# A change to a kernel

A Trainium2 kernel in raw Bass. Each change is traced through the code before it is run; then its result is given, and at the end why.

## The inputs

From the reference program:

~~~python
D_MODEL = 1024
BATCH = 1
SEQ = 1024
DEPTH = 2
N_A_LAYERS = DEPTH // 2
N_B_LAYERS = DEPTH - N_A_LAYERS
CHUNK = 128
GMLP_WIDTH = 2 * D_MODEL
GMLP_GROUPS = 8
N_HEADS = 16
HEAD_DIM = D_MODEL // N_HEADS
D_FF = 4 * D_MODEL
Q_BLOCK = 128
MOD_INIT = 0.5
EPS = 1e-6
kernel_name = "yoco_gmlp_stickbreaking_hybrid"
_drawn_inputs = setup_inputs
def setup_inputs(seed: int = 0) -> dict:
    key = jax.random.key(seed)
    ks = jax.random.split(key, 20)
    D = D_MODEL
    W = GMLP_WIDTH
    def nrm(k, shape, s):
        return jax.random.normal(k, shape, jnp.float32) * s
    return {
        "x": nrm(ks[0], (BATCH, SEQ, D), 1.0),
        "c": nrm(ks[1], (BATCH, D), 1.0),
        "mod_w": nrm(ks[2], (DEPTH, D, 6 * D), MOD_INIT * D ** -0.5),
        "mod_b": nrm(ks[3], (DEPTH, 6 * D), 0.02),
        "norm_g": 1.0 + nrm(ks[4], (DEPTH, 2, D), 0.02),
        "mlp_w_up": nrm(ks[5], (DEPTH, D, D_FF), D ** -0.5),
        "mlp_w_down": nrm(ks[6], (DEPTH, D_FF, D), D_FF ** -0.5),
        "a_w_in": nrm(ks[7], (N_A_LAYERS, D, 2 * W), D ** -0.5),
        "a_v_norm_g": 1.0 + nrm(ks[8], (N_A_LAYERS, W), 0.02),
        "a_w_spatial": nrm(ks[9], (N_A_LAYERS, GMLP_GROUPS, CHUNK, CHUNK), CHUNK ** -0.5),
        "a_b_spatial": 1.0 + nrm(ks[10], (N_A_LAYERS, GMLP_GROUPS, CHUNK), 0.02),
        "a_w_out": nrm(ks[11], (N_A_LAYERS, W, D), W ** -0.5),
        "kv_mod_w": nrm(ks[12], (D, 2 * D), MOD_INIT * D ** -0.5),
        "kv_mod_b": nrm(ks[13], (2 * D,), 0.02),
        "kv_norm_g": 1.0 + nrm(ks[14], (D,), 0.02),
        "kv_w": nrm(ks[15], (D, 2 * D), D ** -0.5),
        "k_norm_g": 1.0 + nrm(ks[16], (HEAD_DIM,), 0.02),
        "b_w_q": nrm(ks[17], (N_B_LAYERS, D, D), D ** -0.5),
        "q_norm_g": 1.0 + nrm(ks[18], (N_B_LAYERS, HEAD_DIM), 0.02),
        "b_w_out": nrm(ks[19], (N_B_LAYERS, D, D), D ** -0.5),
    }
def setup_inputs(seed=0):
    import zlib
    import numpy as np
    out = dict(_drawn_inputs(seed))
    spreads = {}
    factors = {'norm_g': 2.775,
     'a_v_norm_g': 8.0,
     'a_b_spatial': 7.583,
     'kv_mod_b': 6.496,
     'kv_norm_g': 8.0,
     'k_norm_g': 8.0,
     'q_norm_g': 8.0}
    for name, (base, spread) in spreads.items():
        noise = np.random.default_rng([zlib.crc32(name.encode()), seed]).standard_normal(out[name].shape)
        drawn = base * np.exp(spread * noise) if base else spread * noise
        out[name] = __import__('jax').numpy.asarray(drawn.astype(out[name].dtype))
    for name, factor in factors.items():
        out[name] = (out[name] * factor).astype(out[name].dtype)
    return out
~~~

## The kernel

This version passes the check below. Parts that the changes do not touch are left out, as marked.

~~~python
import numpy as np
from contextlib import ExitStack
import concourse.bass as bass
from concourse import mybir
F32 = mybir.dt.float32
F32R = mybir.dt.float32r
ACT = mybir.ActivationFunctionType
ALU = mybir.AluOpType
AX = mybir.AxisListType
P = 128
D = 1024
S = 1024
KT = D // P
HALF = S // 2
# ... lines 15 to 17 left out
NCHUNK = S // CHUNK
FF = 4 * D
HEADS = 16
HD = D // HEADS
# ... lines 22 to 30 left out
T_Q = T_K + D // P
T_O = T_Q + D // P
# ... lines 33 to 87 left out
TOKEN_UNITS = HALVED + [(p, c) for p in range(2, 4) for c in range(NCHUNK)]
ADDED = [[1, 2, 3, 4, 5, 6, 7], [1, 2, 3, 5, 6, 7], [1, 2, 3, 5, 6, 7], [2, 3, 4, 5, 6, 7]]
ADD_BASE = [0, 7, 13, 19]
SUMMED = [7, 7, 10, 13, 16, 19, 23, 25]
# ... lines 92 to 101 stand in the diff
          for part in range(1 if b >= 4 else 2)]
LAST_PIECE = [max(s for s, piece in enumerate(PIECES) if piece[0] == k) for k in range(KT)]
# ... lines 104 to 110 stand in the diff
assert len(PIECES) == STEPS
class Count:
    def __init__(self, c, s=0, i=None):
        self.c, self.s, self.i = c, (s if i is not None else 0), i
    def __add__(self, n):
        return Count(self.c + n, self.s, self.i)
    def __sub__(self, n):
        return self + (-n)
    def __mul__(self, n):
        return Count(self.c * n, self.s * n, self.i)
    def __floordiv__(self, n):
        assert self.s % n == 0
        return Count(self.c // n, self.s // n, self.i)
    def __mod__(self, n):
        assert self.s % n == 0
        return self.c % n
    @property
    def v(self):
        if self.i is None or self.s == 0:
            return self.c
        return self.i * self.s + self.c
def build(nc, xT, cT, wt, modw, modb, ng, vg, qkg, spw, spb, out):
    with ExitStack() as ctx:
        sem_names = """
            small_in xa_in xb_in
            m0_in0 m0_in1 m0_in2 m0_in3 m0_in4 m0_in5 m0_in6 m0_in7 raw_in0 raw_in1 mod_in spw_in vg_in x_back
            x_spilled vs_out0 vs_out1 kq_out0 kq_out1 qk_in0 qk_in1 v_in0 v_in1 y_out consts w_hi w_lo
            m0_mul_pool m0_mul_dve mod_mul mod_red mod_mm mod_vec av_done sq_done s_added col_full
# ... lines 139 to 145 stand in the diff
        def at(name, shape, dt, off):
            return nc.alloc_sbuf_tensor_at(name, shape, dt, offset=base + off)
        KB = 1024
        RX, RB, RH, RR, RW, RC = 0, 32 * KB, 96 * KB, 160 * KB, 192 * KB, 200 * KB
        X = at("X", [P, KT, S], F32, RX)
        H_HI = at("H_HI", [P, KT, S], F32R, RH)
        H_LO = at("H_LO", [P, KT, S], F32R, RH + 32 * KB)
        W_HI = at("W_HI", [P, 8, RING * P], F32R, RR)
        W_LO = at("W_LO", [P, 8, RING * P], F32R, RR + 16 * KB)
        RAW = at("RAW", [P, 2, 1024], F32, RW)
        MODRAW = at("MODRAW", [P, 8, P], F32, RC)
        co = [RC + 4 * KB]
# ... lines 158 to 162 left out
        ONES = small("ONES", P)
# ... lines 164 to 168 left out
        CC = small("CC", KT)
        BS = small("BS", GROUPS)
        IDENT = small("IDENT", P)
# ... lines 172 to 191 left out
        UZ_HI = [at(f"UZ_HI{e}", [P, 4, S], F32R, RH + 32 * KB * e) for e in range(2)]
        UZ_LO = [at(f"UZ_LO{e}", [P, 4, S], F32R, RH + 32 * KB * e + 16 * KB) for e in range(2)]
        HID_HI = [at(f"HID_HI{e}", [P, 4, S], F32R, RB + 32 * KB * e) for e in range(2)]
        HID_LO = [at(f"HID_LO{e}", [P, 4, S], F32R, RB + 32 * KB * e + 16 * KB) for e in range(2)]
        MOD0 = at("MOD0", [P, MOD_FIRST, 8, P], F32, RH)
        WS_HI = at("WS_HI", [P, GROUPS, CHUNK], F32R, RX)
        WS_LO = at("WS_LO", [P, GROUPS, CHUNK], F32R, RX + 4 * KB)
        VC_HI = at("VC_HI", [P, 3, W // 2], F32R, RX + 8 * KB)
        VC_LO = at("VC_LO", [P, 3, W // 2], F32R, RX + 20 * KB)
        GBC = at("GBC", [P, W], F32, RX + 24 * KB)
        VSQ = at("VSQ", [P, 2, 2 * P], F32, RX + 8 * KB)
        VSS = at("VSS", [P, NCHUNK, W // P // 2], F32, RX + 10 * KB)
        WS_RAW = at("WS_RAW", [P, GROUPS, CHUNK], F32, RX + 16 * KB)
        KSQ = at("KSQ", [P, S], F32, RB + 32 * KB)
        KRAW = at("KRAW", [P, 2, S], F32, RB + 36 * KB)
        KN = at("KN", [P, S], F32, RB + 44 * KB)
        KOUT = [at("KOUTA", [P, 2, S], F32R, RB + 48 * KB), at("KOUTB", [P, 2, S], F32R, RB + 24 * KB)]
        VST = at("VST", [P, 2, 2, P], F32, RB + 56 * KB)
        BLK = at("BLK", [P, 2], F32, RB + 60 * KB)
        RKR = at("RKR", [P, 2 * KT, HD], F32, RB)
# ... lines 212 to 221 stand in the diff
        OT_HI = at("OT_HI", [P, KT, S], F32R, RB)
        OT_LO = at("OT_LO", [P, KT, S], F32R, RB + 32 * KB)
        PS = ctx.enter_context(nc.psum_tensor("PS", [P, 8, HALF], F32))
        RSP = PS[:, 4:6, :]
        KCOL = PS[:, 7, 0:2 * KT]
        MODPS = PS[:, 6, 0:MODS]
        def acc(slot):
            return PS[:, 2 * slot:2 * slot + 2, :]
        def flat(ap):
            return ap.rearrange("p a b -> p (a b)")
        def strip_scores(k, w):
            return flat(PS[:, BANK[k]:BANK[k] + 2, :])[:, 0:w] if w > HALF else PS[:, BANK[k], 0:w]
        XD = nc.dram_tensor("x_scratch", [P, KT, S], F32).ap()
        VD = nc.dram_tensor("v_scratch", [KT, NCHUNK, P, P], F32).ap()
        QKD = nc.dram_tensor("qk_scratch", [KT, P, 4, S], F32).ap()
# ... lines 237 to 244 left out
        def load_raw(sp, n):
            if n.i is not None or n.c >= 2:
                sp.wait_ge(sem["w_lo"], (n - 1).v)
            sp.dma_start(RAW[:, n % 2, :], wt[n.v]).then_inc(sem[f"raw_in{n % 2}"], 16)
# ... lines 249 to 252 left out
        def cut_hi(act, n):
            act.wait_ge(sem[f"raw_in{n % 2}"], ((n // 2) * 16 + 16).v)
            if n.i is not None or n.c >= RING:
                act.wait_ge(sem["acc_full"], read_before(n).v)
            act.activation(ring_view(W_HI, n), raw_view(n), ACT.Copy).then_inc(sem["w_hi"], 1)
        def cut_lo(dve, n):
            dve.wait_ge(sem["w_hi"], (n + 1).v)
            dve.tensor_tensor(ring_view(W_LO, n), raw_view(n), ring_view(W_HI, n).bitcast(F32),
                              ALU.subtract).then_inc(sem["w_lo"], 1)
# ... lines 262 to 275 left out
        def _(sp):
# ... lines 277 to 310 left out
            sp.wait_ge(sem["sp_z"], 2 * NCHUNK)
            sp.wait_ge(sem["sp_zd"], 2 * NCHUNK)
# ... lines 313 to 315 left out
            def m_tiles(first, stop, ld_mod, i=None, step=0, t_end=TILES):
                for t in range(first, stop):
# ... lines 318 to 320 left out
                    if ld_mod is not None:
# ... lines 322 to 324 left out
            load_raw(sp, Count(T_M0 + 1))
            for j in range(T_M0 - 3, T_M0 + 1):
                load_mod(sp, Count(j))
            for n in range(T_M0 + 2, T_M0 + 5):
                load_raw(sp, Count(n))
            m_tiles(T_M0, T_M0 + 4, None)
            with sp.Fori(0, 2) as i:
# ... lines 332 to 336 left out
            kv_loads = {1: 5, 13: 6, 14: 7, 16: 8, 19: 9, 23: 10, 25: 11, 31: 12}
            for u, (pair, chunk) in enumerate(TOKEN_UNITS):
                if u in kv_loads:
                    load_raw(sp, Count(T_KV_V + kv_loads[u]))
# ... lines 341 to 349 stand in the diff
                sp.dma_start(dst[0:HD], QKD[j.v, r, 0:3]).then_inc(sem[f"qk_in{par}"], 16)
                sp.dma_start(dst[HD:P, 0:2], QKD[j.v, r, 0:2]).then_inc(sem[f"qk_in{par}"], 16)
                sp.dma_start(dst[HD:P, 2:3], QKD[j.v, r, 3:4]).then_inc(sem[f"qk_in{par}"], 16)
            def kq_store(c):
# ... lines 354 to 365 left out
            for c in range(2 * KT + 1):
                for n in KQ_LOADS.get(c, ()):
                    if T_K + n > T_KV_V + 12:
                        load_raw(sp, Count(T_K + n))
# ... lines 370 to 376 left out
                    sp.wait_ge(sem["t_done"], 16 * 4)
                    for par in range(2):
                        load_qk(Count(0), par)
                if c == 2 * KT:
# ... lines 381 to 410 stand in the diff
            with sp.Fori(0, 3) as i:
                m_tiles(T_M1 + 4, T_M1 + 20, None, i, 16)
            m_tiles(T_M1 + 52, T_M1 + 64, None)
            for k in range(KT):
# ... lines 415 to 418 left out
        def _(pool):
            pool.memset(ONES[:], 1.0).then_inc(sem["consts"], 1)
            pool.memset(EPSC[:], EPS).then_inc(sem["consts"], 1)
            pool.memset(IDENT[:], 0.0).then_inc(sem["ident_ok"], 1)
            pool.wait_ge(sem["ident_ok"], 1)
            pool.affine_select(out=IDENT[:], in_=IDENT[:], compare_op=ALU.not_equal, fill=1.0, base=0,
                               pattern=[[-1, P]], channel_multiplier=1).then_inc(sem["ident_ok"], 1)
            cb = CC[:].unsqueeze(2).to_broadcast([P, 8, P])
# ... lines 427 to 430 left out
            def mod_products(first, stop):
                with pool.Fori(first, stop) as i:
# ... lines 433 to 442 left out
            pool.memset(BLK[0:HD, 0:1], 1.0).then_inc(sem["consts"], 1)
            pool.memset(BLK[HD:P, 1:2], 1.0).then_inc(sem["consts"], 1)
            pool.wait_ge(sem["t_done"], 16 * 4)
            pool.memset(NEGF[:], 0.0).then_inc(sem["mask_raw"], 1)
            pool.wait_ge(sem["mask_raw"], 1)
            pool.affine_select(out=NEGF[:], in_=NEGF[:], compare_op=ALU.is_gt, fill=MASKED, base=0,
# ... lines 449 to 470 stand in the diff
            act.wait_ge(sem["consts"], 2)
            def square(s, q, u, src, direct):
                if u is not None:
                    act.wait_ge(sem["acc_free"], freed(u))
                if direct is not None:
# ... lines 476 to 486 left out
            def rms_root(s, half):
                act.wait_ge(sem["col_full"], 2 * s + half + 1)
                act.activation(RSC[:, 4 * half:4 * half + 4], PS[:, 7, 4 * half:4 * half + 4], ACT.Sqrt,
# ... lines 490 to 531 left out
            act.activation(WS_HI[:], WS_RAW[:], ACT.Copy).then_inc(sem["ws_hi"], 1)
# ... lines 533 to 546 left out
            for u in range(2 * NCHUNK):
# ... lines 548 to 557 left out
                z.then_inc(sem["sp_z"], 1)
# ... lines 559 to 568 left out
            def uz_cut(q, j):
                u = turn_unit(q, j)
                act.wait_ge(sem["acc_full"], u + 1)
                act.activation(UZ_HI[q % 2][:, j, :], flat(acc(u % 2)), ACT.Copy).then_inc(sem["uz_hi"], 1)
# ... lines 573 to 635 left out
            for half in range(2):
                act.wait_ge(sem["t_done"], 16 * 2 + 16)
                act.activation(RSB[:, half_of(half)], RSP[:, half, :], ACT.Copy).then_inc(sem["rs_kept"], 1)
# ... lines 639 to 648 left out
            def kq_root(c):
                act.wait_ge(sem["kq_full"], c + 1)
                if c:
                    act.wait_ge(sem["kq_rec"], c)
                act.activation(RK[:], KCOL, ACT.Sqrt, bias=EPSC[:, 0:1], scale=1.0 / HD).then_inc(sem["kq_sqrt"], 1)
            def kq_hi(c):
                if c >= 2:
                    act.wait_ge(sem[f"kq_out{c % 2}"], 32 * (c // 2))
                if c < KT:
                    act.wait_ge(sem["kq_norm"], c + 1)
                    act.activation(KOUT[c % 2][:, 0, :], KN[:], ACT.Copy).then_inc(sem["kq_hi"], 1)
# ... lines 660 to 662 left out
            def kq_period(c):
# ... lines 664 to 669 left out
                for n in KQ_CUTS.get(c, ()):
                    if T_K + n > T_KV_V + 10:
                        cut_hi(act, Count(T_K + n))
# ... lines 673 to 679 left out
            def sig(h, par, k, pair):
                b = STRIPS[k]
                w = (KT - b) * P
                z = strip_scores(k, w)
# ... lines 684 to 726 stand in the diff
                           SCR[:, q:4:2, HALF:S] if q < 2 else None)
                else:
                    half, a = divmod(q - 4, 2)
                    square(3, q, U_O + q, X[:, 4 + 2 * a:6 + 2 * a, half_of(half)], None)
            for j in range(5):
                cut_hi(act, Count(T_O + j + AHEAD))
# ... lines 733 to 740 left out
            cut_hi(act, Count(T_M1))
            cut_hi(act, Count(T_M1 + 1))
            for i in range(4, 8):
                hi_piece(4, i)
            cut_hi(act, Count(T_M1 + 2))
# ... lines 746 to 751 left out
        def _(dve):
# ... lines 753 to 772 left out
            def inverse(s, half):
# ... lines 774 to 778 left out
                dve.tensor_tensor(diag(s, half).rearrange("p (c t) -> p c t", c=4),
                                  IDENT[:].unsqueeze(1).to_broadcast([P, 4, P]),
                                  r.unsqueeze(2).to_broadcast([P, 4, P]), ALU.mult).then_inc(sem["diag_ok"], 1)
# ... lines 782 to 841 left out
            def v_rest(n, u, chunk, pair):
# ... lines 843 to 848 left out
                dve.tensor_reduce(VSS[:, chunk, bass.ds(pair.v, 1)], sq, AX.X, ALU.add).then_inc(sem["v_ss"], 1)
# ... lines 850 to 869 left out
            dve.tensor_tensor(WS_LO[:], WS_RAW[:], WS_HI[:].bitcast(F32), ALU.subtract).then_inc(sem["ws_lo"], 1)
# ... lines 871 to 874 left out
            def sp_cut(u):
# ... lines 876 to 878 left out
                dve.scalar_tensor_tensor(VC_LO[:, u % 3, :], v, RSTDV[:, r:r + 1], VC_HI[:, u % 3, :].bitcast(F32),
                                         ALU.mult, ALU.subtract).then_inc(sem["sp_lo"], 1)
            sp_cut(0)
            sp_cut(1)
            for u in range(2 * NCHUNK):
# ... lines 884 to 893 left out
                z.then_inc(sem["sp_zd"], 1)
            dve.wait_ge(sem["sp_z"], 2 * NCHUNK)
            dve.wait_ge(sem["sp_zd"], 2 * NCHUNK)
# ... lines 897 to 921 left out
            def uz_cut(q, j):
                u = turn_unit(q, j)
                dve.wait_ge(sem["uz_hi"], 4 * q + j + 1)
                dve.tensor_tensor(UZ_LO[q % 2][:, j, :], flat(acc(u % 2)), UZ_HI[q % 2][:, j, :].bitcast(F32),
                                  ALU.subtract).then_inc(sem["acc_free"], 1)
# ... lines 927 to 980 left out
            def hid_lo(hx, u, hi, lo):
                dve.wait_ge(sem["hid_hi"], (hx * 2 + 2).v)
                dve.tensor_tensor(lo, acc(u % 2), hi.bitcast(F32), ALU.subtract).then_inc(sem["acc_free"], 1)
# ... lines 984 to 1055 left out
            for u in range(16, 4 * NCHUNK):
                pair, chunk = divmod(u, NCHUNK)
# ... lines 1058 to 1066 left out
            def kq_inverse(c):
# ... lines 1068 to 1070 left out
                if c < KT:
                    dve.tensor_copy(RKR[:], RK[:].unsqueeze(2).to_broadcast([P, 2 * KT, HD])
                                    ).then_inc(sem["kq_rec"], 1)
# ... lines 1074 to 1079 left out
                dve.tensor_scalar(to, RK[:].rearrange("p (j x) -> p j x", j=2), -HD ** -0.5, None, ALU.mult
                                  ).then_inc(sem["kq_rec"], 1)
# ... lines 1082 to 1118 left out
            dve.tensor_copy(IDR[:], IDENT[:]).then_inc(sem["mask_ok"], 1)
            def stick(h, par, k, first):
                n, b = h * KT + k, STRIPS[k]
                w = (KT - b) * P
                dve.wait_ge(sem["keep_ok"], (n + 1).v)
                if not (first and k < 4):
# ... lines 1125 to 1164 stand in the diff
                    add_squares(3, q, SCR[:, q - 2:4:2, HALF:S])
                else:
                    add_squares(3, q, total(3, (q - 4) // 2))
            for j in range(4):
                cut_lo(dve, Count(T_O + j + AHEAD))
# ... lines 1170 to 1172 left out
            cut_lo(dve, Count(T_O + 4 + AHEAD))
            dve.wait_ge(sem["x_back_hi"], 16)
# ... lines 1175 to 1199 left out
        def _(pe):
# ... lines 1201 to 1204 left out
            def column_sums(s, half):
                pe.wait_ge(sem["s_added"], SUMMED[2 * s + half])
                for c in range(4):
                    to = PS[:, 7, 4 * half + c:4 * half + c + 1]
                    if s == 0:
                        mm = pe.matmul(to, total(0, 0)[:, half, c * P:(c + 1) * P], ONES[:, 0:1], start=True, stop=True)
                    else:
                        for m in range(2):
                            mm = pe.matmul(to, total(s, half)[:, m, c * P:(c + 1) * P], ONES[:, 0:1],
                                           start=(m == 0), stop=(m == 1))
                mm.then_inc(sem["col_full"], 1)
# ... lines 1216 to 1218 left out
            def wide_unit(n, u, m_hi, m_lo, between=None):
# ... lines 1220 to 1222 left out
                for half in range(2):
                    sl = half_of(half)
                    for k in range(8):
                        mm = three(PS[:, 2 * slot + half, :], W_HI[:, k, s * P:(s + 1) * P],
# ... lines 1227 to 1229 left out
                mm.then_inc(sem["acc_full"], 1)
            def quad(n, u, m_hi, m_lo, piece, at_quarter):
                for i in range(4):
# ... lines 1233 to 1239 left out
                    for x, (b, k) in enumerate(turns):
# ... lines 1241 to 1243 left out
                        mm = three(PS[:, 2 * slot + b, :], W_HI[:, k, s * P:(s + 1) * P],
                                   W_LO[:, k, s * P:(s + 1) * P], m_hi[:, k, sl], m_lo[:, k, sl], k == 0, k == 7)
                        if x == 15:
                            mm.then_inc(sem["acc_full"], 1)
                        if x % 4 == 3:
                            at_quarter(i, x // 4)
            def narrow_halved(n, u, m_hi, m_lo, ready, s, jm=None):
                for i in range(8):
# ... lines 1252 to 1256 left out
                    for m in range(2):
                        for k in range(4):
                            if i == 0 and m == 0:
                                ready(k)
                            mm = three(PS[:, 2 * slot + m, :], W_HI[:, 2 * k + m, r * P:(r + 1) * P],
# ... lines 1262 to 1265 left out
                    mm.then_inc(sem["acc_full"], 1)
# ... lines 1267 to 1270 left out
            def narrow_units(n, u, m_hi, m_lo, ready=None):
                s = n % RING
                pe.wait_ge(sem["w_lo"], (n + 1).v)
                for m in range(2):
                    slot = (u + m) % 2
                    pe.wait_ge(sem["acc_free"], freed(u + m - 2).v)
                    for half in range(2):
                        sl = slice(half * HALF, (half + 1) * HALF)
                        for k in range(4):
                            if ready is not None and m == 0 and half == 0:
                                ready(k)
                            mm = three(PS[:, 2 * slot + half, :], W_HI[:, 2 * k + m, s * P:(s + 1) * P],
                                       W_LO[:, 2 * k + m, s * P:(s + 1) * P], m_hi[:, k, sl], m_lo[:, k, sl],
                                       k == 0, k == 3)
                    mm.then_inc(sem["acc_full"], 1)
            def token_unit(n, chunk, slot, piece=None):
                s, sl, dst = n % RING, slice(chunk * CHUNK, (chunk + 1) * CHUNK), PS[:, 2 * slot, 0:2 * P]
                for k in range(8):
# ... lines 1289 to 1293 left out
                    mm = pe.matmul(dst, H_HI[:, k, sl], lo, start=False, stop=(k == 7))
                mm.then_inc(sem["acc_full"], 1)
            pe.wait_ge(sem["consts"], 1)
            for m in MOD_ORDER:
                if m in MOD_PE:
                    pe.wait_ge(sem["small_in"], 80)
                    pe.wait_ge(sem[f"m0_in{m // 2}"], 16)
                    for k in range(KT):
                        mm = pe.matmul(PS[:, 6, m:m + 1], MOD0[:, m, k, :], CC[:, k:k + 1], start=(k == 0),
                                       stop=(k == KT - 1))
                    mm.then_inc(sem["mod_mm"], 1)
# ... lines 1305 to 1315 left out
            for u, (pair, chunk) in enumerate(HALVED):
                pe.wait_ge(sem["w_lo"], 2 * pair + 2)
# ... lines 1318 to 1331 left out
            for u in range(2 * NCHUNK):
# ... lines 1333 to 1337 left out
                else:
                    pe.wait_ge(sem["sp_z"], u - 1)
                    pe.wait_ge(sem["sp_zd"], u - 1)
                for g in range(4):
                    sl = slice(g * 2 * P, (g + 1) * 2 * P)
                    dst = PS[:, 2 * (u % 2) + g // 2, (g % 2) * 2 * P:(g % 2 + 1) * 2 * P]
                    mm = three(dst, WS_HI[:, 4 * half + g, :], WS_LO[:, 4 * half + g, :], VC_HI[:, u % 3, sl],
                               VC_LO[:, u % 3, sl], True, True)
                mm.then_inc(sem["acc_full"], 1)
            pe.wait_ge(sem["sp_z"], 2 * NCHUNK)
            pe.wait_ge(sem["sp_zd"], 2 * NCHUNK)
# ... lines 1349 to 1358 left out
            def uz_turn(q, j):
                u = turn_unit(q, j)
                pe.wait_ge(sem["acc_free"], freed(u - 2))
                for chunk in range(NCHUNK):
                    c = (4 * q + j) * P
                    mm = pe.transpose(PS[:, 2 * (u % 2) + chunk // 4, (chunk % 4) * P:(chunk % 4 + 1) * P],
                                      V[:, (chunk + 4) % 8, c:c + P], IDENT[:])
                mm.then_inc(sem["acc_full"], 1)
# ... lines 1367 to 1398 left out
            def mlp(s, t0, u0, mods, piece):
                quad(Count(t0), Count(u0), H_HI, H_LO, piece, second_half(s))
                with pe.Fori(0, 3) as i:
                    for a in range(2):
                        jm = Count(mods + 8 * a, 16, i) if mods is not None else None
                        up(Count(t0 + 4 + 8 * a, 16, i), Count(u0 + 4 + 12 * a, 24, i), jm)
                        before = Count(u0, 24, i) if a == 0 else Count(u0 + 4, 24, i)
# ... lines 1406 to 1412 left out
            for u, (pair, chunk) in enumerate(TOKEN_UNITS):
                pe.wait_ge(sem["w_lo"], T_KV_V + 2 * pair + 2)
# ... lines 1415 to 1420 left out
            def head_sums(c):
# ... lines 1422 to 1425 left out
                for n in range(KT):
                    mm = pe.matmul(KCOL[:, 2 * n:2 * n + 2], KSQ[:, n * P:(n + 1) * P], BLK[:], start=True, stop=True)
                mm.then_inc(sem["kq_full"], 1)
            def head_roots(c):
                pe.wait_ge(sem["kq_rec"], c + 1)
# ... lines 1431 to 1434 left out
                for n in range(KT):
                    mm = pe.transpose(RSP[:, n // 4, (n % 4) * P:(n % 4 + 1) * P],
                                      flat(RKR[:, 2 * n:2 * n + 2, :]), IDENT[:])
                mm.then_inc(sem["kq_bc"], 1)
# ... lines 1439 to 1453 left out
            def scores(h, par, s, first):
                k, part, w = PIECES[s]
                b = STRIPS[k]
                if s == 0:
                    pe.wait_ge(sem[f"qk_in{par}"], ((h // 2) * 48 + 48).v)
                if part == 0 and not (first and par == 0 and k < 2):
                    before = h * KT + FREED_BY[k] if k >= 2 else (h - 1) * KT + FREED_BY[k]
                    pe.wait_ge(sem["scanned"], (before + 1).v)
                q = QK[:, par, 2, b * P:(b + 1) * P]
                c = b * P + part * HALF
                dst = PS[:, BANK[k] + part, :]
                pe.matmul(dst[:, 0:w], q, QK[:, par, 0, c:c + w], start=True, stop=False)
# ... lines 1466 to 1525 stand in the diff
                if (i, x) == (2, 2):
                    spread(3, 0)
            for j in range(4):
                wide_unit(Count(T_O + j), Count(U_O + j), OT_HI, OT_LO)
            quad(Count(T_O + 4), Count(U_O + 4), OT_HI, OT_LO, None, first_half)
# ... lines 1531 to 1580 left out
~~~

## The check

Each version is built for the chip and then run in the instruction-level simulator with its race detector on. The run must end, and the outputs must be finite and agree with the reference within bounds. A version can fail by a data race, a semaphore race, a deadlock, NaN or inf, wrong values, a read of memory that it has not written, or a refusal by the build. The simulator fills memory that was never written with NaN and refuses most reads of bytes that still belong to an earlier tile.

## Change 1, to the kernel above

~~~diff
--- before.py
+++ after.py
@@ -92,10 +92,8 @@
 def add_number(s, q):
     return ADD_BASE[s] + ADDED[s].index(q)
 HALF_UNITS = {4: (4, 0), 5: (6, 0), 6: (4, 1), 7: (6, 1), 8: (0, 0), 9: (2, 0), 10: (0, 1), 11: (2, 1)}
-KQ_CUTS = {0: (3,), 1: (4,), 2: (5,), 3: (6,), 4: (7,), 7: (8, 9), 8: (10, 11), 11: (12, 13), 12: (14, 15),
-           13: (16,), 14: (17,), 15: (18,)}
-KQ_LOADS = {0: (5,), 1: (6,), 2: (7,), 3: (8,), 4: (9,), 7: (10, 11), 8: (12, 13), 11: (14, 15), 12: (16, 17),
-            13: (18,), 14: (19,), 15: (20,)}
+KQ_CUTS = {0: (3,), 1: (4,), 2: (5,), 3: (6,), 4: (7,), 7: (8, 9), 8: (10, 11), 11: (12, 13), 12: (14, 15)}
+KQ_LOADS = {0: (5,), 1: (6,), 2: (7,), 3: (8,), 4: (9,), 7: (10, 11), 8: (12, 13), 11: (14, 15)}
 STRIP = [sum((KT - j) * P for j in range(b)) for b in range(KT + 1)]
 STRIPS = [0, 1, 2, 3, 4, 5, 6, 7]
 PIECES = [(k, part, min((KT - b) * P - part * HALF, HALF)) for k, b in enumerate(STRIPS)
@@ -104,7 +102,6 @@
 GROUP = [(g, j) for g in (0, 1) for j in range(KT - 1, 4 * g - 1, -1)]
 STEPS = len(GROUP)
 G_ENDS = (8, 12)
-LAG = 2
 BANK = [0, 2, 0, 2, 0, 1, 2, 3]
 FREED_BY = [5, 7, 0, 1, 2, 2, 3, 3]
 MASKED = -2.0 ** 100
@@ -139,7 +136,7 @@
             rs_sqrt rs_rec diag_ok rs_full rs_kept t_done h_hi h_lo v_gelu v_sq v_ss v_gain v_rms v_rstd ws_mask
             ws_hi ws_lo sp_hi sp_lo acc_full acc_free u_gelu uz_hi relu_done hid_hi kq_sq kq_full
             kq_sqrt kq_inv kq_rec kq_bc kq_norm kq_hi kq_lo ident_ok mask_raw mask_ok z_full keep_ok scanned
-            a_ok at_full at_act at_dve o_hi o_lo x_back_hi sp_z sp_zd
+            a_ok at_full at_kept o_hi o_lo x_back_hi sp_z sp_zd
         """.split()
         sem = {n: ctx.enter_context(nc.semaphore(n)) for n in sem_names}
         base = -(-nc.sbuf_base // 32) * 32
@@ -212,10 +209,11 @@
         RK = at("RK", [P, 2 * KT], F32, RC)
         RQ = at("RQ", [P, KT * 2 * KT], F32, RC + 64)
         QK = at("QK", [P, 2, 3, S], F32R, RX)
-        A = at("A", [P, 2, STRIP[KT]], F32, RH)
+        A = [at(f"A{b}", [P, STRIP[KT]], F32, off + (b % 2) * STRIP[KT] * 4) for b, off in enumerate((RR, RR, RH, RH))]
         KEEP = at("KEEP", [P, 4, S + 8], F32, RH + 36 * KB)
         VH = at("VH", [P, 2, NCHUNK, P], F32, RH + 36 * KB + 4 * (S + 8) * 4)
-        AT = at("AT", [P, 3, HALF], F32, RX + 24 * KB)
+        AT = [at(f"AT{b}", [P, HALF], F32, off) for b, off in enumerate(
+            (RX + 24 * KB, RX + 26 * KB, RX + 28 * KB, RH + 36 * KB + 4 * (S + 8) * 4 + 8 * KB))]
         NEG = at("NEG", [P, P], F32R, RX + 30 * KB)
         IDR = at("IDR", [P, P], F32R, RX + 30 * KB + 512)
         NEGF = at("NEGF", [P, P], F32, RX + 31 * KB)
@@ -341,9 +339,8 @@
                 sp.wait_ge(sem["acc_free"], freed(U_KV_V + u))
                 sp.dma_start(VD[2 * pair:2 * pair + 2, chunk].rearrange("h p d -> p h d"),
                              VST[:, u % 2, :, :]).then_inc(sem[f"vs_out{u % 2}"], 16)
-            def load_v(h, par):
-                sp.dma_start(VH[:, par, :, :], VD[(h // 2).v].rearrange("c p d -> p c d")
-                             ).then_inc(sem[f"v_in{par}"], 16)
+            def load_v(j, par):
+                sp.dma_start(VH[:, par, :, :], VD[j.v].rearrange("c p d -> p c d")).then_inc(sem[f"v_in{par}"], 16)
             def load_qk(j, par):
                 dst = QK[:, par].bitcast(F32)
                 r = slice(HD * par, HD * par + HD)
@@ -381,30 +378,35 @@
                     for b in range(2):
                         sp.wait_ge(sem[f"vs_out{b}"], 16 * 2 * NCHUNK)
                     sp.wait_ge(sem["acc_full"], U_O)
-                    for par in range(2):
-                        load_v(Count(0), par)
+                    for j in range(2):
+                        load_v(Count(j), j)
             sp.wait_ge(sem["kq_out0"], 32 * KT)
             sp.wait_ge(sem["kq_out1"], 32 * KT)
             def next_qk(h, j, par):
                 sp.wait_ge(sem["z_full"], ((h + 1) * STEPS).v)
                 load_qk(j, par)
-            def next_v(h, j, par):
-                sp.wait_ge(sem["av_done"], (h * STEPS).v)
-                load_v(j * 2, par)
+            def next_v(j, par):
+                sp.wait_ge(sem["av_done"], ((j - 1) * 2 * STEPS).v)
+                load_v(j, par)
             next_qk(Count(0), Count(1), 0)
-            with sp.Fori(0, 6) as i:
-                next_qk(Count(1, 2, i), Count(1, 1, i), 1)
-                next_v(Count(1, 2, i), Count(1, 1, i), 0)
-                next_qk(Count(2, 2, i), Count(2, 1, i), 0)
-                next_v(Count(2, 2, i), Count(1, 1, i), 1)
-            next_qk(Count(13), Count(7), 1)
-            next_v(Count(13), Count(7), 0)
-            next_v(Count(14), Count(7), 1)
+            next_qk(Count(1), Count(1), 1)
+            with sp.Fori(0, 3) as i:
+                for b in range(2):
+                    j = Count(1 + b, 2, i)
+                    next_qk(j * 2, j + 1, 0)
+                    next_qk(j * 2 + 1, j + 1, 1)
+                    next_v(j + 1, b)
+            sp.wait_ge(sem["at_full"], 2 * STEPS * (KT - 1))
+            load_raw(sp, Count(T_O))
+            load_raw(sp, Count(T_O + 1))
             sp.wait_ge(sem["z_full"], HEADS * STEPS)
             sp.dma_start(X[:, 0:4, :], XD[:, 0:4, :]).then_inc(sem["x_back"], 16)
+            load_raw(sp, Count(T_O + 2))
+            load_raw(sp, Count(T_O + 3))
             sp.wait_ge(sem["av_done"], HEADS * STEPS)
-            sp.wait_ge(sem["o_lo"], 2 * HEADS)
+            sp.wait_ge(sem["o_lo"], 2 * KT)
             sp.dma_start(X[:, 4:8, :], XD[:, 4:8, :]).then_inc(sem["x_back_hi"], 16)
+            load_raw(sp, Count(T_O + 4))
             for t in range(T_O, T_O + 8):
                 load_raw(sp, Count(t + 5))
             m_tiles(T_M1, T_M1 + 4, None)
@@ -449,22 +451,20 @@
                                pattern=[[1, P]], channel_multiplier=-1).then_inc(sem["mask_raw"], 1)
             pool.wait_ge(sem["acc_full"], U_O)
             pool.memset(KEEP[:, :, 0:1], 1.0).then_inc(sem["ident_ok"], 1)
-            def share(h, par, k, first):
-                n, b = h * KT + k, STRIPS[k]
-                w = (KT - b) * P
-                pool.wait_ge(sem["scanned"], (n + 1).v)
-                if k == 0 and not first:
-                    pool.wait_ge(sem["at_full"], ((h - 1) * STEPS).v)
-                pool.tensor_tensor(A[:, par, STRIP[b]:STRIP[b] + w], KEEP[:, k % 4, 0:w], KEEP[:, k % 4, 1:w + 1],
-                                   ALU.subtract).then_inc(sem["a_ok"], 1)
-            def head(h, par, first):
+            def head(h, b, before):
                 for k in range(KT):
-                    share(h, par, k, first)
-            for par in range(2):
-                head(Count(par), par, True)
-            with pool.Fori(0, HEADS // 2 - 1) as i:
-                for par in range(2):
-                    head(Count(2 + par, 2, i), par, False)
+                    n, t = h * KT + k, STRIPS[k]
+                    w = (KT - t) * P
+                    pool.wait_ge(sem["scanned"], (n + 1).v)
+                    if k == 0 and before is not None:
+                        pool.wait_ge(sem["at_full"], (before * 2 * STEPS).v)
+                    pool.tensor_tensor(A[b][:, STRIP[t]:STRIP[t] + w], KEEP[:, k % 4, 0:w], KEEP[:, k % 4, 1:w + 1],
+                                       ALU.subtract).then_inc(sem["a_ok"], 1)
+            for b in range(4):
+                head(Count(b), b, None)
+            with pool.Fori(0, HEADS // 4 - 1) as i:
+                for b in range(4):
+                    head(Count(4 + b, 4, i), b, Count(1 + b // 2, 2, i))
         @block.scalar
         def _(act):
             act.sem_inc(sem["v_gelu"], 2)
@@ -684,43 +684,47 @@
                 act.wait_ge(sem["z_full"], (h * STEPS + LAST_PIECE[k] + 1).v)
                 act.activation(z, z, ACT.Sigmoid, scale=RQ[:, bass.ds((pair * 2 * KT + 2 * b + par).v, 1)]
                                ).then_inc(sem["keep_ok"], 1)
-            def at_copy(h, s, first):
-                g, j = GROUP[s]
-                n = h * STEPS + s
+            def at_copy(pair, x, q, first):
+                g, j = GROUP[q]
+                step = pair * STEPS + q
                 w = min(j - 4 * g + 1, 4) * P
-                act.wait_ge(sem["at_full"], (n + 1).v)
-                if not (first and s < 3):
-                    act.wait_ge(sem["av_done"], (n - 2).v)
-                act.activation(AT[:, s % 3, 0:w], PS[:, 4 + s % 2, 0:w], ACT.Copy).then_inc(sem["at_act"], 1)
-            def o_cut(h, par, g, pair):
-                r = slice(HD * par, HD * par + HD)
-                act.wait_ge(sem["av_done"], (h * STEPS + G_ENDS[g]).v)
-                act.activation(OT_HI[r, bass.ds(pair.v, 1), g * HALF:(g + 1) * HALF],
-                               PS[r, 6 + g, :].unsqueeze(1), ACT.Copy).then_inc(sem["o_hi"], 1)
-            def phase(h, par, pair0, pair1, pair2, second):
+                act.wait_ge(sem["at_full"], (step * 2 + x + 1).v)
+                if not (first and q < 2):
+                    act.wait_ge(sem["av_done"], (step * 2 - 2).v)
+                act.activation(AT[q % 2 * 2 + x][:, 0:w], PS[:, 4 + x, 0:w], ACT.Copy).then_inc(sem["at_kept"], 1)
+            def o_cut(pair, g):
+                act.wait_ge(sem["av_done"], (pair * 2 * STEPS + 2 * G_ENDS[g]).v)
+                act.activation(OT_HI[:, bass.ds(pair.v, 1), g * HALF:(g + 1) * HALF],
+                               PS[:, 6 + g, :].unsqueeze(1), ACT.Copy).then_inc(sem["o_hi"], 1)
+            def phase(h, par, pair, back, ended, first):
                 for s in range(STEPS):
-                    if pair1 is not None and s % 2 == 0:
-                        at_copy(h - 1, s, second)
-                    if pair2 is not None and s == LAG + 1:
-                        o_cut(h - 2, par, 1, pair2)
-                    if pair1 is not None and s == 8 + LAG:
-                        o_cut(h - 1, 1 - par, 0, pair1)
-                    if pair0 is not None:
+                    if back is not None:
+                        at_copy(back, s % 2, 6 * par + s // 2, first)
+                    if ended is not None and s == 3:
+                        o_cut(ended, 1)
+                    if back is not None and (par, s) == (1, 7):
+                        o_cut(back, 0)
+                    if pair is not None:
                         for k in range(KT):
                             if LAST_PIECE[k] == s:
-                                sig(h, par, k, pair0)
-                    if pair1 is None and s == 3:
+                                sig(h, par, k, pair)
+                    if h.c == 0 and s == 3:
                         kq_root(2 * KT - 1)
+                        act.wait_ge(sem["kq_rec"], 2 * KT)
+                    if h.c >= HEADS and s in (4, 6, 8) and par == 0:
+                        cut_hi(act, Count(T_O + s // 2 - 2))
+            def pair_phases(pair, back, ended, first):
+                for par in range(2):
+                    phase(pair * 2 + par, par, pair, back, ended if par == 0 else None, first)
             act.wait_ge(sem["acc_full"], U_O)
             act.wait_ge(sem["kq_rec"], 2 * KT - 1)
-            phase(Count(0), 0, Count(0), None, None, False)
-            act.wait_ge(sem["kq_rec"], 2 * KT)
-            phase(Count(1), 1, Count(0), Count(0), None, True)
-            with act.Fori(0, 7) as i:
-                phase(Count(2, 2, i), 0, Count(1, 1, i), Count(0, 1, i), Count(0, 1, i), False)
-                phase(Count(3, 2, i), 1, Count(1, 1, i), Count(1, 1, i), Count(0, 1, i), False)
-            phase(Count(HEADS), 0, None, Count(KT - 1), Count(KT - 1), False)
-            o_cut(Count(HEADS - 1), 1, 1, Count(KT - 1))
+            pair_phases(Count(0), None, None, False)
+            pair_phases(Count(1), Count(0), None, True)
+            with act.Fori(0, 6) as i:
+                pair_phases(Count(2, 1, i), Count(1, 1, i), Count(0, 1, i), False)
+            for par in range(2):
+                phase(Count(HEADS + par), par, None, Count(KT - 1), Count(KT - 2) if par == 0 else None, False)
+            o_cut(Count(KT - 1), 1)
             def square_o(q):
                 if q < 4:
                     square(3, q, U_O + q, X[:, q, :].rearrange("p (h t) -> p h t", h=2),
@@ -1125,40 +1129,34 @@
                     dve.wait_ge(sem["a_ok"], (n - 3).v)
                 dve.tensor_tensor_scan(KEEP[:, k % 4, 1:1 + w], strip_scores(k, w), ONES[:, 0:1].to_broadcast([P, w]),
                                        1.0, ALU.mult, ALU.min).then_inc(sem["scanned"], 1)
-            def at_copy(h, s, first):
-                g, j = GROUP[s]
-                n = h * STEPS + s
-                w = min(j - 4 * g + 1, 4) * P
-                dve.wait_ge(sem["at_full"], (n + 1).v)
-                if not (first and s < 3):
-                    dve.wait_ge(sem["av_done"], (n - 2).v)
-                dve.tensor_copy(AT[:, s % 3, 0:w], PS[:, 4 + s % 2, 0:w]).then_inc(sem["at_dve"], 1)
-            def o_cut(h, par, g, pair):
-                r = slice(HD * par, HD * par + HD)
-                dve.wait_ge(sem["o_hi"], (h * 2 + g + 1).v)
-                o = (r, bass.ds(pair.v, 1), slice(g * HALF, (g + 1) * HALF))
-                dve.tensor_tensor(OT_LO[o], PS[r, 6 + g, :].unsqueeze(1), OT_HI[o].bitcast(F32), ALU.subtract
+            def o_cut(pair, g):
+                dve.wait_ge(sem["o_hi"], (pair * 2 + g + 1).v)
+                o = (slice(0, P), bass.ds(pair.v, 1), slice(g * HALF, (g + 1) * HALF))
+                dve.tensor_tensor(OT_LO[o], PS[:, 6 + g, :].unsqueeze(1), OT_HI[o].bitcast(F32), ALU.subtract
                                   ).then_inc(sem["o_lo"], 1)
-            def phase(h, par, pair1, pair2, second):
+            def phase(h, par, back, ended, first):
                 for s in range(STEPS):
-                    if pair1 is not None and s % 2 == 1:
-                        at_copy(h - 1, s, second)
-                    if pair2 is not None and s == LAG + 1:
-                        o_cut(h - 2, par, 1, pair2)
-                    if pair1 is not None and s == 8 + LAG:
-                        o_cut(h - 1, 1 - par, 0, pair1)
+                    if ended is not None and s == 4:
+                        o_cut(ended, 1)
+                    if back is not None and (par, s) == (1, 8):
+                        o_cut(back, 0)
                     for k in range(KT):
                         if LAST_PIECE[k] == s and h.c < HEADS:
-                            stick(h, par, k, pair1 is None)
-                    if pair1 is None and s == 3:
+                            stick(h, par, k, first)
+                    if h.c == 0 and s == 3:
                         kq_inverse(2 * KT - 1)
-            phase(Count(0), 0, None, None, False)
-            phase(Count(1), 1, Count(0), None, True)
-            with dve.Fori(0, 7) as i:
-                phase(Count(2, 2, i), 0, Count(0, 1, i), Count(0, 1, i), False)
-                phase(Count(3, 2, i), 1, Count(1, 1, i), Count(0, 1, i), False)
-            phase(Count(HEADS), 0, Count(KT - 1), Count(KT - 1), False)
-            o_cut(Count(HEADS - 1), 1, 1, Count(KT - 1))
+                    if h.c >= HEADS and s in (5, 7, 9) and par == 0:
+                        cut_lo(dve, Count(T_O + s // 2 - 2))
+            def pair_phases(pair, back, ended):
+                for par in range(2):
+                    phase(pair * 2 + par, par, back, ended if par == 0 else None, back is None and par == 0)
+            pair_phases(Count(0), None, None)
+            pair_phases(Count(1), Count(0), None)
+            with dve.Fori(0, 6) as i:
+                pair_phases(Count(2, 1, i), Count(1, 1, i), Count(0, 1, i))
+            for par in range(2):
+                phase(Count(HEADS + par), par, Count(KT - 1), Count(KT - 2) if par == 0 else None, False)
+            o_cut(Count(KT - 1), 1)
             dve.wait_ge(sem["x_back"], 32)
             def add_o(q):
                 if q < 4:
@@ -1466,60 +1464,64 @@
                 if part == 0:
                     pe.matmul(dst[:, 0:P], IDR[:], NEG[:], start=False, stop=False)
                 pe.matmul(dst[:, 0:w], q, QK[:, par, 1, c:c + w], start=False, stop=True).then_inc(sem["z_full"], 1)
-            def evacuated(h, s):
-                return ("at_act", "at_dve")[s % 2], (h * (STEPS // 2) + s // 2 + 1).v
-            def turn(h, par, s, first):
-                g, j = GROUP[s]
-                if s == 0:
+            def turn(pair, x, q, b, first):
+                g, j = GROUP[q]
+                h, step = pair * 2 + x, pair * STEPS + q
+                if q == 0:
                     pe.wait_ge(sem["a_ok"], (h * KT + 4).v)
                     if first:
                         pe.wait_ge(sem["kq_norm"], KT)
                         pe.wait_ge(sem["kq_sqrt"], 2 * KT)
-                if s == 8:
+                if q == 8:
                     pe.wait_ge(sem["a_ok"], (h * KT + 8).v)
-                if not (first and s < 2):
-                    name, count = evacuated(h - 1, s + 10) if s < 2 else evacuated(h, s - 2)
-                    pe.wait_ge(sem[name], count)
-                for b in range(min(j - 4 * g + 1, 4)):
-                    t = 4 * g + b
+                if not (first and q == 0):
+                    pe.wait_ge(sem["at_kept"], (step * 2 + x - 1).v)
+                for m in range(min(j - 4 * g + 1, 4)):
+                    t = 4 * g + m
                     c = STRIP[t] + (j - t) * P
-                    mm = pe.transpose(PS[:, 4 + s % 2, b * P:(b + 1) * P], A[:, par, c:c + P], IDENT[:])
+                    mm = pe.transpose(PS[:, 4 + x, m * P:(m + 1) * P], A[2 * b + x][:, c:c + P], IDENT[:])
                 mm.then_inc(sem["at_full"], 1)
-            def weigh(h, par, s, first):
-                g, j = GROUP[s]
+            def weigh(pair, q, b):
+                g, j = GROUP[q]
                 w = min(j - 4 * g + 1, 4) * P
-                if s == 0:
-                    pe.wait_ge(sem[f"v_in{par}"], ((h // 2) * 16 + 16).v)
-                if j == KT - 1 and not first:
-                    pe.wait_ge(sem["o_lo"], (h * 2 + g - 1).v)
-                name, count = evacuated(h, s)
-                pe.wait_ge(sem[name], count)
-                pe.matmul(PS[:, 6 + g, 0:w], VH[:, par, j, :], AT[:, s % 3, 0:w], start=(j == KT - 1),
-                          stop=(j == 4 * g)).then_inc(sem["av_done"], 1)
-            def phase(h, par, n_back, first):
+                if q == 0:
+                    pe.wait_ge(sem[f"v_in{b}"], ((pair // 2) * 16 + 16).v)
+                if j == KT - 1 and (pair.i is not None or pair.c > 0):
+                    pe.wait_ge(sem["o_lo"], (pair * 2 + g - 1).v)
+                pe.wait_ge(sem["at_kept"], (pair * 2 * STEPS + 2 * q + 2).v)
+                for x in range(2):
+                    r = slice(HD * x, HD * x + HD)
+                    pe.matmul(PS[r, 6 + g, 0:w], VH[:, b, j, r], AT[q % 2 * 2 + x][:, 0:w], start=(j == KT - 1),
+                              stop=(j == 4 * g)).then_inc(sem["av_done"], 1)
+            def phase(h, par, back, b, before, first):
                 for s in range(STEPS):
-                    if n_back >= 1:
-                        turn(h - 1, 1 - par, s, n_back == 1)
+                    q = 6 * par + s // 2
+                    if back is not None:
+                        turn(back, s % 2, q, b, before is None)
                     if h.c < HEADS:
                         scores(h, par, s, first)
-                    if n_back == 0 and s == 0:
+                    if h.c == 0 and s == 0:
                         head_sums(2 * KT - 1)
-                    if s >= LAG and n_back >= 1:
-                        weigh(h - 1, 1 - par, s - LAG, n_back == 1)
-                    elif s < LAG and n_back >= 2:
-                        weigh(h - 2, par, s + STEPS - LAG, False)
+                    if s % 2 == 1 and back is not None:
+                        if q:
+                            weigh(back, q - 1, b)
+                        elif before is not None:
+                            weigh(before, STEPS - 1, 1 - b)
+            def pair_phases(pair, back, b, before, first):
+                for par in range(2):
+                    phase(pair * 2 + par, par, back, b, before, first)
             pe.wait_ge(sem["acc_free"], freed(U_O - 1))
             pe.wait_ge(sem["ident_ok"], 3)
             pe.wait_ge(sem["mask_ok"], 2)
-            phase(Count(0), 0, 0, True)
-            phase(Count(1), 1, 1, True)
-            with pe.Fori(0, 7) as i:
-                phase(Count(2, 2, i), 0, 2, False)
-                phase(Count(3, 2, i), 1, 2, False)
-            phase(Count(HEADS), 0, 2, False)
-            for s in range(STEPS - LAG, STEPS):
-                weigh(Count(HEADS - 1), 1, s, False)
-            pe.wait_ge(sem["o_lo"], 2 * HEADS)
+            pair_phases(Count(0), None, None, None, True)
+            pair_phases(Count(1), Count(0), 0, None, False)
+            with pe.Fori(0, 3) as i:
+                for b in range(2):
+                    pair_phases(Count(2 + b, 2, i), Count(1 + b, 2, i), 1 - b, Count(b, 2, i), False)
+            for par in range(2):
+                phase(Count(HEADS + par), par, Count(KT - 1), 1, Count(KT - 2), False)
+            weigh(Count(KT - 1), STEPS - 1, 1)
+            pe.wait_ge(sem["o_lo"], 2 * KT)
             def first_half(i, x):
                 if (i, x) == (2, 1):
                     column_sums(3, 0)
~~~

### Trace

1. Hunks in order.
 - KQ_CUTS and KQ_LOADS lose entries 16 to 20, which are T_O to T_O+4 (T_O = T_K + 16). LAG goes.
 - Semaphores: at_act and at_dve become at_kept.
 - Tiles: A becomes four tiles (two at RR, two at RH). AT becomes four tiles, the fourth after VH.
 - SP: V is loaded per pair, the qk/v order changes, and the T_O loads move to the end of attention.
 - Pool: A has four buffers.
 - ACT: makes all AT copies, does 128-row o_cut, and cuts T_O in the tail.
 - DVE: loses at_copy, does 128-row o_cut, and takes three cut_lo.
 - PE: transposes two heads alternately into banks 4 and 5. weigh writes 64-row halves of banks 6 and 7.

2. Placement. STRIP[8] = 36·128 = 4608 floats = 18432 B. A[0] is 160–178 KB and A[1] is 178–196 KB, so both cover W_HI and W_LO (160–192 KB) and RAW slot 0 (192–196 KB). A[2] and A[3] take RH to RH+36 KB, where KEEP begins. AT[3] starts at 36864+16512+8192 = 61568, where VH ends, and stops at 63616, below the 65536 of the H region. The other AT tiles stop at RX+30 KB, where NEG begins.

3. Does the first write of A[0] or A[1] hit live weights? Pool has `pool.wait_ge(sem["acc_full"], U_O)`. By then every projection before O has read the ring, and PE waited w_lo for those tiles, so ACT and DVE have finished with RAW. No raw load is outstanding: KQ_LOADS stops at 15 and KQ_CUTS cuts 15. This closes. AT[3] overlies H_LO, and ACT's own `act.wait_ge(sem["acc_full"], U_O)` covers it.

4. Do the T_O loads overwrite A[1]? STEPS = 8+4 = 12. SP waits `at_full` 2·12·7 = 168. PE increments once per turn, 24 per pair, so 168 is the end of pair 6, the last user of A[0] and A[1]; pair 7 uses A[2] and A[3]. MATMULs complete in program order, as the Trainium skill's TensorE page states, so 168 covers every earlier transpose. ACT's cut_hi(T_O) into W_HI follows its at_copy waits of 169 and up. DVE follows w_hi. Closed.

5. Cut sequence. ACT cuts at s = 4, 6, 8: s//2−2 = 0, 1, 2. DVE at 5, 7, 9: also 0, 1, 2. Loads T_O and T_O+1 come first. T_O+2 waits w_lo = T_O+1, given by DVE at s=5, before ACT needs it at s=8. T_O+3 waits T_O+2. T_O+4 comes after o_lo and waits T_O+3, which DVE gave at s=9. The old lists had cut through T_O+2 and loaded through T_O+4, the same state that the later loops continue from. There is no cycle.

6. Transposes. turn(pair,x,q) waits at_kept ≥ 2·step+x−1. The previous user of bank 4+x is copy (step−1,x), number 2(step−1)+x+1, which is the same value. For pair 0, q=0 it waits kq_norm 8 and kq_sqrt 16 instead, covering RSP and KCOL. a_ok 8h+4 covers strips 0–3, and 8h+8 at q=8 covers 4–7. ACT waits at_full 2·step+x+1, matching PE's order of x=0 on even s and x=1 on odd s.

7. AT reuse. Slot q%2·2+x was last read by weigh(step−2). The wait av_done ≥ 2·step−2 = 2(step−1) means steps 0 to step−2, two increments each, are done. Twelve is even, so parity holds across pairs. Could it deadlock? PE issues turn(q,0), turn(q,1), weigh(q−1). Copy (q,0) needs weigh(q−2), issued before turn(q,0). Weigh(q−1) waits 24·pair+2(q−1)+2 copies, all of turns already issued. It closes.

8. Output banks. weigh(pair,q=0) into bank 6 waits o_lo 2·pair−1, and q=8 into bank 7 waits 2·pair. DVE's o_lo order is (p,0),(p,1), so these are the previous pair's cuts of those banks. For pair 1, bank 6 is awaited at 1, given in PE phase 1's second half. ACT's o_cut(back,0) at (1,7) waits 24p+16: weigh(7) is issued at par 1, s=5. o_cut(ended,1) at s=3 waits 24p+24: weigh(before,11) is issued at s=1. DVE trails by one step. While bank 6 is cut, PE writes bank 7, so there is no collision.

9. Are two weigh groups in one bank safe? x=0 writes partitions 0–63 and x=1 writes 64–127. The PSUM page of the Trainium skill makes start clear only the written quadrants of the bank, so the groups are independent. Different column tiles may share a bank. Output start partition 64 is an allowed column position, and VH[:, b, j, r] has 64 columns to match. K remains 128. Both operands are F32 and N ≤ 512. Legal.

10. V loads. SP for j=1..6: next_v(j+1, b) waits av_done 24j, so pairs through j−1 are done. Slot b = (j−1)%2 = (j+1)%2. PE's b for back is 1−b, the parity of 1+b+2i, and for before it is the other. v_in waits (pair//2)·16+16: pair 7 waits 64, the fourth load of slot 1. The qk loads for pair j+1 wait only on scores of pair j, and precede the V wait that ends at PE phase j+1, s=1. No cycle. Strides 2 and 4 divide by 2, so the Count assertions hold.

11. Pool. Head 4+b+4i reuses A[b] after at_full 24(1+b//2+2i), the end of pair b//2+2i. Head 4 (i=0) waits 24, reached at the end of PE phase pair 1, before its own scores. For pair 3, heads 6 and 7 wait 48, the end of pair 2's phase. No cycle through a_ok and stick.

12. First phase. ACT at h.c==0, s=3 calls kq_root(15), then waits kq_rec 16. DVE calls kq_inverse(15) after sticks 0 and 1, whose sig ACT has already issued. PE issued head_sums(15) at s=0. It closes. `h.c == 0` is false in the loops, where c is at least 4.

13. Tail. Phases 16 and 17 run turn for pair 7; the final weigh(7,11,1) follows. av_done total 8·24 = 192 = HEADS·STEPS; o_lo total 16 = 2·KT, as SP and PE wait. X[:,4:8] overwrites AT[0..2] only after both. X[:,0:4] overwrites only QK, after z_full 192. H rewrites for the MLP are partly left out, but follow O units that PE starts after o_lo 16.

14. Weighing. No fault was found. The riskiest access is the T_O weight load and cut over A[0] and A[1], closed by `sp.wait_ge(sem["at_full"], 2 * STEPS * (KT - 1))` and the at_copy waits. The 64-row column tiles are next, and the quadrant rule closes them. Left-out tiles remain a small uncertainty. The forecast is a pass.

Verdict before the run: it passes the check (chance of passing: 87 in 100).

### Result

The version passed the check. It also gave the right result on a Trainium2 chip.

## Why change 1 passed

A near version deadlocked:

~~~text
DeadlockException: Deadlock detected!
simulate(): machine quiescent with 5 timeline(s) still parked — deadlock:
  Core 0: PE waits for SP, SP waits for PE.
  The program has branches, so an instruction said to be still to come may never run.
  Core 0: PE is stuck at I-13168 (RegisterAlu, just before kernel.py:1463): qk_in0 (Sem122) is 96 and must be >= 144. SP I-889 (DMACopy, kernel.py:347) adds 16 on each pass of its loop, and SP is stuck in that loop at I-16136; 8 more instructions would add to it.
[cut]
~~~

From that version to this one:

~~~diff
--- before.py
+++ after.py
@@ -389,12 +389,12 @@
                 sp.wait_ge(sem["av_done"], ((j - 1) * 2 * STEPS).v)
                 load_v(j, par)
+            next_qk(Count(0), Count(1), 0)
+            next_qk(Count(1), Count(1), 1)
             with sp.Fori(0, 3) as i:
-                for par in range(2):
-                    j = Count(par, 2, i)
+                for b in range(2):
+                    j = Count(1 + b, 2, i)
                     next_qk(j * 2, j + 1, 0)
                     next_qk(j * 2 + 1, j + 1, 1)
-                    next_v(j + 2, par)
-            next_qk(Count(12), Count(7), 0)
-            next_qk(Count(13), Count(7), 1)
+                    next_v(j + 1, b)
             sp.wait_ge(sem["at_full"], 2 * STEPS * (KT - 1))
             load_raw(sp, Count(T_O))
~~~

The easiest place to break is the order in which SP refills QK and VH. `next_v` waits `((j - 1) * 2 * STEPS).v` on av_done. For pair 2 that is 24, so all of pair 0 must be weighed. PE issues `weigh(before, STEPS - 1, 1 - b)` at s = 1 of pair 2's first phase. At s = 0, `scores` has already waited for qk_in0 at (4 // 2) * 48 + 48 = 144, the third load of that half.

In the near version the first trip had j = 0. It loaded pair 1's QK, which brings qk_in0 to 96, and then called `next_v(j + 2, par)`, waiting for av_done 24. PE could reach only 22 before it needed 144. The message shows those two numbers, 96 and 144, and PE and SP waiting for each other. It does not name SP's wait; by the code it is the one on av_done, since a PE that has reached head 4 has already passed the z_full counts that the first trip waits for.

Here pair 1's QK is loaded before the loop and `j = Count(1 + b, 2, i)` starts at 1. `next_qk(j * 2, j + 1, 0)` and `next_qk(j * 2 + 1, j + 1, 1)` load pair 2 before `next_v(j + 1, b)` waits for 24. Each later trip keeps the same order. The rule comes from the code's wait counts; the message confirms PE's side of it.

The trace in hindsight. Step 10 decided it: QK for pair j+1 "precede the V wait that ends at PE phase j+1, s=1", which is exactly the order that the near version lacked. Its counts recompute: av_done 24j, and v_in 64 for pair 7. One slip, in step 1: "KQ_CUTS and KQ_LOADS lose entries 16 to 20" holds for KQ_LOADS only; KQ_CUTS loses 16, 17 and 18. Step 5 has this right. Steps 3 and 5 rest partly on left-out lines, such as the DVE side of the KQ cuts, and step 13 leaves the later H rewrites open. The simulator's pass settles those doubts for the simulated schedule; the chip run gave the right result.

To carry over. When a loader's order changes, find for each blocking wait the consumer instruction that satisfies it, and check that every load the consumer needs before that instruction is issued ahead of the wait.
